# A change to a kernel

A Trainium2 kernel in raw Bass. Each change is traced through the code before it is run; then its result is given, and at the end why.

## The inputs

From the reference program:

~~~python
D_MODEL = 1024
BATCH = 1
SEQ = 512
DEPTH = 2
LRU_WIDTH = D_MODEL
LRU_BLOCKS = 8
LRU_BLOCK = LRU_WIDTH // LRU_BLOCKS
CONV_WIDTH = 4
LRU_C = 8.0
FOX_HEADS = 16
FOX_HEAD_DIM = D_MODEL // FOX_HEADS
FOX_WIDTH = FOX_HEADS * FOX_HEAD_DIM
FOX_BLOCK = 128
MLSTM_HEADS = 8
MLSTM_HEAD_DIM = D_MODEL // MLSTM_HEADS
MLSTM_WIDTH = MLSTM_HEADS * MLSTM_HEAD_DIM
MLSTM_CHUNK = 64
N_BRANCHES = 3
PEER_HEADS = 8
PEER_TOPK = 16
N_KEYS = 128
N_EXPERTS = N_KEYS * N_KEYS
PEER_QDIM = 256
PEER_HALF = PEER_QDIM // 2
PEER_BLOCK = 64
NORM_EPS = 1e-6
IN_SIZES = (LRU_WIDTH, 3 * FOX_WIDTH, FOX_HEADS, 3 * MLSTM_WIDTH, 2 * MLSTM_HEADS, MLSTM_WIDTH, N_BRANCHES * D_MODEL)
IN_COLS = LRU_WIDTH + 3 * FOX_WIDTH + FOX_HEADS + 3 * MLSTM_WIDTH + 2 * MLSTM_HEADS + MLSTM_WIDTH + N_BRANCHES * D_MODEL
kernel_name = 'hybrid_rglru_fox_mlstm_peer'
~~~

The reference program's inputs, by name, type and shape:

~~~text
x: float32 [1, 512, 1024]
norm1_w: float32 [2, 1024]
w_in: float32 [2, 1024, 11296]
lru_conv_w: float32 [2, 4, 1024]
lru_conv_b: float32 [2, 1024]
lru_wa: float32 [2, 8, 128, 128]
lru_ba: float32 [2, 1024]
lru_wx: float32 [2, 8, 128, 128]
lru_bx: float32 [2, 1024]
lru_lambda: float32 [2, 1024]
fox_fgate_b: float32 [2, 16]
mlstm_igate_b: float32 [2, 8]
mlstm_fgate_b: float32 [2, 8]
mlstm_norm_w: float32 [2, 1024]
merge_gate_b: float32 [2, 3072]
w_br_lru: float32 [2, 1024, 1024]
w_br_fox: float32 [2, 1024, 1024]
w_br_mlstm: float32 [2, 1024, 1024]
w_out: float32 [2, 1024, 1024]
norm2_w: float32 [2, 1024]
peer_wq: float32 [2, 1024, 2048]
peer_subkeys1: float32 [2, 128, 128]
peer_subkeys2: float32 [2, 128, 128]
peer_u: float32 [2, 16384, 1024]
peer_v: float32 [2, 16384, 1024]
final_norm_w: float32 [1024]
~~~

## The kernel

This version passes the check below. Parts that the changes do not touch are left out, as marked.

~~~python
from contextlib import ExitStack
from itertools import chain
import concourse.bass as bass
from concourse import mybir
import numpy as np
F32 = mybir.dt.float32
F32R = mybir.dt.float32r
I32 = mybir.dt.int32
U32 = mybir.dt.uint32
ALU = mybir.AluOpType
ACT = mybir.ActivationFunctionType
AX = mybir.AxisListType
ds = bass.ds
P = 128
SEQ = 512
# ... lines 16 to 20 left out
FOX_H, FOX_D = 16, 64
ML_H, ML_D = 8, 128
# ... lines 23 to 34 left out
NROW = ML_H + FOX_H
# ... lines 36 to 40 left out
NCHUNK = N_KEYS
# ... lines 42 to 45 left out
KEPT = 2
SPILLED = NCHUNK // 4 - KEPT
# ... lines 48 to 76 left out
class Count:
    def __init__(self, sem, plan, credit=0):
        self.sem, self.plan, self.credit, self.start = sem, plan, credit, {}
        n = 0
        for phase, (iters, per) in plan.items():
            self.start[phase] = n
            n += iters * per
        self.total = n
    def at(self, L, phase, i, n):
        return L * self.total + i * self.plan[phase][1] + (self.start[phase] + n + self.credit)
# ... lines 87 to 120 left out
def build(nc, x_in, w_stream, w_lru, pvec, nrows, fnorm, u_tab, v_tab, out):
    g_spill = nc.dram_tensor("g_spill", (NCHUNK // 4, P, 4 * ND), F32).ap()
    w_spill = nc.dram_tensor("w_spill", (NB, P, NCHUNK * WB), F32).ap()
    with ExitStack() as ctx:
        def sb(name, shape, dt=F32):
            return ctx.enter_context(nc.sbuf_tensor(name, shape, dt))
        def sem(name):
            return ctx.enter_context(nc.semaphore(name))
        bank = [ctx.enter_context(nc.psum_tensor(f"bank{b}", [P, SEQ], F32)) for b in range(2)]
# ... lines 130 to 133 left out
        vg = sb("vg", [P, 2 * KC, SEQ])
        hn_at = nc.sbuf_base
        hn = sb("hn", [P, TT, D])
        big_at = nc.sbuf_base
        big = sb("big", [P, 2 * KC, SEQ])
        att_at = nc.sbuf_base
        att = sb("att", [P, 8192])
# ... lines 141 to 143 left out
        x = sb("x", [P, TT, D])
# ... lines 145 to 150 left out
        xT = sb("xT", [P, KC, SEQ], F32R)
        junk = nc.alloc_sbuf_tensor_at("junk", [P, KC, SEQ], F32, offset=xT_at)
        w_hi = [sb(f"w_hi{b}", [P, D], F32R) for b in range(2)]
        w_lo = [sb(f"w_lo{b}", [P, D], F32R) for b in range(2)]
        ring = [sb(f"ring{s}", [P, D]) for s in range(4)]
        pv = sb("pv", [P, PV_KEPT])
        nwb = sb("nwb", [P, D])
        yT = big[:, 0:KC, :]
        merged = big[:, KC:2 * KC, :]
        bflat = big[:, :, :].rearrange("p a n -> p (a n)")
# ... lines 161 to 171 stand in the diff
        iota_i = sb("iota_i", [P, TOPK], I32)
        iota_f = sb("iota_f", [P, TOPK])
        stat = sb("stat", [P, 6, TT])
        nwc = sb("nwc", [P, 2, KC])
        hb = sb("hb", [P, 5 * KC])
        nsp = sb("nsp", [P, KC])
        hnw = sb("hnw", [P, KC])
        lp = sb("lp", [P, 3, KC])
        first_expert = sb("first_expert", [P, 1])
        iota_k = sb("iota_k", [P, N_KEYS])
        iota_ki = sb("iota_ki", [P, N_KEYS], I32)
        rows = og[0:NROW, 0:5, :]
        cum = og[0:NROW, 5, :]
        g_row = og[0:ML_H, 6, :]
        G_row = og[0:ML_H, 7, :]
# ... lines 187 to 194 stand in the diff
        f_row = floor[0:NROW, 0, :]
        i_row = floor[0:ML_H, 1, :]
        pickw = floor[:, 0, 0:P]
        lruw = att[:, 6656:6656 + 8 * P].rearrange("p (s g n) -> p s g n", s=4, g=2)
        wgate = att[:, 7680:7680 + KC * GATES]
        gt = [att[:, 6656 + j * SEQ:6656 + (j + 1) * SEQ] for j in range(2)]
        mtmp = att[:, 7680:7680 + SEQ]
# ... lines 202 to 205 left out
        TH = qk
        sc = att[:, 0:1024].rearrange("p (a n) -> p a n", a=2)
        pr = att[:, 1024:2048].rearrange("p (a n) -> p a n", a=2)
        pT = att[:, 2048:3072].rearrange("p (a n) -> p a n", a=2)
        cb = att[:, 3072:4096].rearrange("p (a n) -> p a n", a=2)
        ytok = att[:, 4096:4608].rearrange("p (t n) -> p t n", t=TT)
        nmax, rsum, rinv = (floor[:, 0, 16 * n:16 * n + 16] for n in range(3))
        E = att[:, 0:4096].rearrange("p (a s n) -> p a s n", a=2, s=4)
        gb = att[:, 4096:4608]
        gdm = att[:, 4608:5120].rearrange("p (s n) -> p s n", s=4)
        em = att[:, 5120:6144].rearrange("p (a n) -> p a n", a=2)
        hh = att[:, 6144:7168].rearrange("p (a n) -> p a n", a=2)
        sq = att[:, 7168:8192].rearrange("p (a n) -> p a n", a=2)
# ... lines 219 to 231 left out
        eqb = att[:, 1024:2048]
        tv = att[:, 2048:2176].rearrange("p (h n) -> p h n", h=PEER_H)
        pick = att[:, 2432:2816].rearrange("p (a k) -> p a k", a=3)
        e1, e2, wts = (pick[:, n, :] for n in range(3))
        wts_s = att[:, 2816:2944]
        actv = att[:, 2944:3072]
        gact = att[:, 3072:3200]
        coef = att[:, 3200:3328]
        ssum = att[:, 3328:3336]
        posu = att[:, 3336:3464].bitcast(U32)
        vflat = vg[:, :, :].rearrange("p a n -> p (a n)")
        wst_at = [vflat[:, 4096:8192], att[:, 4096:8192]]
# ... lines 244 to 246 left out
        hot = [qk[:, 2 * b:2 * b + 2, :].rearrange("p z (t n) -> p z t n", n=N_KEYS) for b in range(2)]
# ... lines 248 to 254 left out
        gin = [qk[:, :, :].rearrange("p a n -> p (a n)")[:, 0:4 * ND].rearrange("p (s n) -> p s n", s=4),
               bflat[:, 0:4 * ND].rearrange("p (s n) -> p s n", s=4)]
        cf = [att[:, n * ND:(n + 1) * ND] for n in range(2)]
# ... lines 258 to 262 left out
        def dcol(buf, at):
            return buf[:, ds(at, 1)]
        subk = pcol("sub", 0, 2 * P).rearrange("p (a n) -> p a n", a=2)
        x_loaded = sem("x_loaded")
# ... lines 267 to 272 stand in the diff
        lruw_ready = sem("lruw_ready")
        w_ready = [sem(f"w_ready{s}") for s in range(4)]
        proj_done = sem("proj_done")
        g_ready = [sem(f"g_ready{q}") for q in range(NG)]
        g_stored = [sem(f"g_stored{s}") for s in range(4)]
# ... lines 278 to 286 left out
        drained_sem = [sem(f"drained{b}") for b in range(8)]
        drained = [Count(drained_sem[s], {p: (n, 1) for p, n in DRAINS.items()}, 1) for s in range(4)]
        work = [dict(N1=(1, 1), G=(1, int(b == 0)), LRU=(2, 2), COLS=(1, int(b == 3)),
                     FQ=(4, (8, 8, 16, 22)[b]), MQ=(4, (4, 4, 6, 6)[b]), N2=(1, 1), WQ=(4, 1),
# ... lines 291 to 314 left out
        y_hi_ready = Count(sem("y_hi_ready"), dict(LRU=(2, 1), FQ=(4, 2), MQ=(4, 1), MC=(4, 1)))
        y_lo_ready = Count(sem("y_lo_ready"), dict(LRU=(1, 2), FQ=(4, 1), MQ=(4, 1), MC=(4, 1)))
# ... lines 317 to 324 left out
        la_ready = Count(sem("la_ready"), dict(LRU=(2, 1)))
        ea_ready = Count(sem("ea_ready"), dict(LRU=(2, 2)))
        q_ready = Count(sem("q_ready"), dict(LRU=(2, 1)))
# ... lines 328 to 334 stand in the diff
        gdm_ready = Count(sem("gdm_ready"), dict(MQ=(4, 2)))
        dec_ready = Count(sem("dec_ready"), dict(MQ=(4, 8)))
        wts_ready = Count(sem("wts_ready"), dict(MQ=(4, 8)))
# ... lines 338 to 358 left out
        dve_step = Count(sem("dve_step"), dict(
            P=(1, 17), GE=(1, 1), LRU=(1, 32), G=(1, 22), FQ=(4, 16), MQ=(4, 6),
            WQ=(3, 82)))
# ... lines 362 to 365 left out
        def stand(eng):
            eng.sem_inc(waits_taken, 1)
# ... lines 368 to 379 left out
        def drnd(L, phase, i):
            return L * NDRAIN + i + DRAIN0[phase]
# ... lines 382 to 389 left out
        def _(sp):
# ... lines 391 to 416 left out
            def store_gelu(L, i, s):
                sp.wait_ge(drained_sem[s], drnd(L, "UE", i) + 2)
                sp.dma_start(g_spill[ds(i, 1), :, s * ND:(s + 1) * ND].rearrange("o p n -> (o p) n"), gst[s])\
                    .then_inc(g_stored[s], 16)
# ... lines 421 to 423 left out
            def load_weights(i, q):
                sp.dma_start(win[q].rearrange("p b i t -> p b (i t)"),
                             w_spill[0:NB - 1, :, ds(4 * WB * i, 4 * WB)].rearrange("b p n -> p b n")).then_inc(w_loaded[q], 16)
            with sp.Fori(0, DEPTH) as L:
# ... lines 428 to 474 left out
                for s in range(2):
                    sp.wait_ge(split_ready.sem, split_ready.at(L, "UE", ROUNDS["UE"] - 1, s + 3))
                    load_value(L, SPILLED + 1, s)
# ... lines 478 to 480 left out
                for s in range(2, 4):
                    sp.wait_ge(proj_done, slots_done(L, "VE", 1, s - 3))
                    load_value(L, SPILLED + 1, s)
                for s in range(4):
                    sp.wait_ge(g_stored[s], 16 * SPILLED * (L + 1) + 16)
                stand(sp)
# ... lines 487 to 506 left out
        def _(pool):
            nc.gpsimd.memset(ident[:, :], 0.0).then_inc(pool_step, 1)
            nc.gpsimd.memset(mask_q[:, :], 0.0).then_inc(pool_step, 1)
            nc.gpsimd.memset(mask_k[:, :], 0.0).then_inc(pool_step, 1)
            nc.gpsimd.memset(ones[:, :], 1.0).then_inc(pool_step, 1)
# ... lines 512 to 518 stand in the diff
                                    base=0, pattern=[[-1, P]], channel_multiplier=1).then_inc(consts_ready, 1)
            nc.gpsimd.affine_select(out=mask_k[:, :], in_=mask_k[:, :], compare_op=ALU.is_ge, fill=-NEG,
                                    base=0, pattern=[[1, P]], channel_multiplier=-1).then_inc(consts_ready, 1)
# ... lines 522 to 531 stand in the diff
                stand(pool)
                nc.gpsimd.indirect_dma_start(
                    out=grow[n % NG], out_offset=None, in_=table,
# ... lines 535 to 544 left out
            def split_parts(b, src, n, L, ph, i, k):
                stand(pool)
                nc.gpsimd.tensor_tensor(w_hi[b][:, 0:n], src, ones[:, 0:1].to_broadcast([P, n]), ALU.mult)\
# ... lines 548 to 557 left out
                    pool.wait_ge(proj_done, slots_done(L, ph, i, s - 1))
                    split_parts(s % 2, ring[s][:, :], D, L, ph, i, s)
            def split_rounds(L, ph):
# ... lines 561 to 566 stand in the diff
                split_round(L, "LRU", 0, (0,))
                pool.wait_ge(filled[4].sem, filled[4].at(L, "G", 0, 1))
                stand(pool)
# ... lines 570 to 577 stand in the diff
                forget_rows(0)
                split_rounds(L, "FV")
                split_rounds(L, "MA")
                with pool.Fori(0, 3) as i:
                    split_round(L, "FQ", i)
                    pool.wait_ge(filled[7].sem, filled[7].at(L, "FQ", i, LAST_C + 1))
                    stand(pool)
                    forget_rows(i + 1)
                split_rounds(L, "MV")
# ... lines 587 to 594 stand in the diff
                stand(pool)
                gate_rows(0)
                split_round(L, "MQ", 0, (2, 3))
                for i in range(1, 4):
                    pool.wait_ge(filled[6].sem, sums(filled, L, f"G{i - 1}1"))
                    pool.wait_ge(filled[7].sem, sums(filled, L, f"M{i - 1}1"))
                    stand(pool)
# ... lines 602 to 627 left out
        def _(pe):
            for b in range(8):
                pe.sem_inc(drained_sem[b], 1)
            pe.wait_ge(consts_ready, 5)
# ... lines 632 to 679 left out
            def project(L, ph, i, s, x, order=None):
                pe.wait_ge(split_ready.sem, split_ready.at(L, ph, i, s + 1))
                pe.wait_ge(drained_sem[s], drnd(L, ph, i) + 1)
# ... lines 683 to 685 left out
            def project_beside(L, ph, i, x, step, slots=range(4)):
                for s in slots:
                    pe.wait_ge(split_ready.sem, split_ready.at(L, ph, i, s + 1))
                    pe.wait_ge(drained_sem[s], drnd(L, ph, i) + 1)
# ... lines 690 to 698 left out
            def tokens_beside(L, ph, i, hi, lo, step):
                for s in range(4):
                    pe.wait_ge(split_ready.sem, split_ready.at(L, ph, i, s + 1))
                    n = 0
                    for t in range(TT):
                        if s == 0:
                            pe.wait_ge(drained_sem[t], drnd(L, ph, i) + 1)
# ... lines 706 to 716 left out
            def project_tokens(L, ph, i, hi, lo):
                for s in range(4):
# ... lines 719 to 721 left out
                    for t in range(TT):
                        if s == 0:
                            pe.wait_ge(drained_sem[t], drnd(L, ph, i) + 1)
# ... lines 725 to 748 left out
            with pe.Fori(0, DEPTH) as L:
# ... lines 750 to 754 left out
                def gate_products(i, slots=range(4)):
                    pe.wait_ge(lruw_ready, 32 * L + (16 * i + 16))
                    for s in slots:
                        pe.wait_ge(drained_sem[s], drnd(L, "LRU", i) + 2)
# ... lines 759 to 776 left out
                merge(L, "MA", y_hi_lru, ("LRU", 0, 2))
                pe.wait_ge(rows_ready.sem, rows_ready.at(L, "G", 0, 3))
                fill_wait(7, L, "COLS", 0, 0)
                stand(pe)
                for t in range(TT):
                    mm = nc.tensor.transpose(bank[7][:, t * ML_H:(t + 1) * ML_H], g_row[:, t * P:(t + 1) * P],
# ... lines 783 to 789 stand in the diff
                        beside = tokens_beside(L, "MV", 0, of_tile(xT), xl_of_tile, 2)
                    pe.wait_ge(sel_ready.sem, sel_ready.at(L, "FQ", i, 1))
                    n6 = n7 = 0
                    for (kind, u), dense in zip(fox_steps(), fox_beside()):
                        t, h = u % 4, u // 4
                        b = 4 + u % 2
# ... lines 796 to 802 stand in the diff
                        elif kind == "S":
                            pp, hp = h // 2, h % 2
                            if u in (0, 8):
# ... lines 806 to 814 stand in the diff
                            fill_wait(6, L, "FQ", i, n6)
                            for kb in range(t + 1):
                                mm = nc.tensor.transpose(bank[6][:, kb * P:(kb + 1) * P],
                                                         pr[:, u % 2, kb * P:(kb + 1) * P], ident[:, :])
                            mm.then_inc(filled[6].sem, 1)
                            n6 += 1
                        elif kind == "V":
                            pe.wait_ge(drained_sem[6], drained[6].at(L, "FQ", i, u + 1))
                            fill_wait(7, L, "FQ", i, n7)
                            for kb in range(t + 1):
                                mm = nc.tensor.matmul(bank[7][:, 0:FOX_D], pT[:, u % 2, kb * P:(kb + 1) * P],
                                                      v_sb[:, kb, ds(4 * FOX_D * i + FOX_D * h, FOX_D)],
# ... lines 827 to 829 left out
                        else:
                            fill_wait(7, L, "FQ", i, n7)
                            for tt in range(TT):
                                mm = nc.tensor.transpose(bank[7][:, tt * P:(tt + 1) * P], ytok[:, tt, :], ident[:, :])
# ... lines 834 to 839 left out
                merge(L, "MB", y_hi, ("FQ", 3, 1))
# ... lines 841 to 844 left out
                    pe.wait_ge(drained_sem[FILL[name]], sums(drained, L, name) - 1)
                def spread(i, p):
                    def one(name, at):
# ... lines 848 to 854 stand in the diff
                def scores_of(i, p):
                    for s in (2 * p, 2 * p + 1):
                        pe.wait_ge(drained_sem[s], drnd(L, "MQ", i) + 2)
                    for s in range(TT):
                        b = 4 + s % 2
                        fill_wait(b, L, "MQ", i, 2 * p + s // 2)
                        nc.tensor.matmul(bank[b][:, 0:SEQ - s * P], qk[:, 2 * p + 1, s * P:(s + 1) * P],
                                         qk[:, 2 * p, s * P:SEQ], start=True, stop=True)\
# ... lines 863 to 870 left out
                                pe.wait_ge(wts_ready.sem, wts_ready.at(L, "MQ", i, 4 * p + s + 1))
# ... lines 872 to 877 left out
                    pe.wait_ge(ready.sem, ready.at(L, "MQ", i, p + 1))
                    sum_wait(name)
                    nc.tensor.matmul(bank[b][:, :], inv[:, :], src[:, p, :], start=True, stop=True)\
                        .then_inc(filled[b].sem, 1)
# ... lines 882 to 888 stand in the diff
                for i in range(4):
                    if i < 3:
                        beside = project_beside(L, "MQ", i + 1, x_parts(xl_mix), 6)
# ... lines 892 to 902 left out
                    dense()
                    mean(i, 0, f"h{i}0", hh, h_ready)
# ... lines 905 to 911 stand in the diff
                    mean(i, 1, f"h{i}1", hh, h_ready)
                    dense()
# ... lines 914 to 923 left out
                def last_heads():
                    def terms(s, chunks):
                        parts = y_parts(y_hi)
                        for c in chunks:
                            for w, part in ((w_hi, 0), (w_lo, 0), (w_hi, 1)):
                                mm = nc.tensor.matmul(bank[s][:, :], w[s % 2][:, c * P:(c + 1) * P], parts(c)[part],
                                                      start=(c == 0 and w is w_hi and part == 0), stop=(c == KC - 1 and part == 1))
                        return mm
                    pe.wait_ge(y_lo_ready.sem, y_lo_ready.at(L, "MQ", 2, 1))
                    for s in range(2, 4):
                        pe.wait_ge(split_ready.sem, split_ready.at(L, "MC", 0, s + 1))
                        pe.wait_ge(drained_sem[s], drnd(L, "MC", 0) + 1)
                        terms(s, range(KC - 2))
                    pe.wait_ge(y_lo_ready.sem, y_lo_ready.at(L, "MQ", 3, 1))
                    for s in range(2, 4):
                        terms(s, (KC - 2,))
                    pe.wait_ge(y7_lo_ready.sem, y7_lo_ready.at(L, "MQ", 0, 1))
# ... lines 941 to 943 left out
                stand(pe)
# ... lines 945 to 954 left out
                with pe.Fori(0, 4) as i:
                    for s in range(4):
                        project(L, "WQ", i, s, query_parts, (0, 2, 4, 6, 1, 3, 5, 7) if s == 0 else None)
                    for s in range(4):
                        pe.wait_ge(drained_sem[s], drnd(L, "WQ", i) + 2)
# ... lines 960 to 966 left out
                def experts(i, s):
                    pe.wait_ge(hi_done.sem, hi_done.at(L, "UE", i, s + 1))
                    pe.wait_ge(drained_sem[(s + 2) % 4], drnd(L, "UE", i) + 1 + s // 2)
# ... lines 970 to 979 left out
                for s in range(2):
                    pe.wait_ge(drained_sem[s], drnd(L, "UE", 0) + 1)
# ... lines 982 to 1011 left out
                for s in range(4):
                    pe.wait_ge(drained_sem[s], drnd(L, "ACC", 0) + 1)
# ... lines 1014 to 1034 left out
                def last_values(i, s):
# ... lines 1036 to 1038 left out
                    for t in range(DENSE):
                        cols = slice(t * P, t * P + P)
                        terms = ((ch, w_hi), (cl, w_hi), (ch, w_lo))
                        for n, (cc, w) in enumerate(terms):
# ... lines 1043 to 1051 left out
                stand(pe)
# ... lines 1053 to 1056 left out
                    expert_values(last, s, False, False)
                last_values(last, 3)
        @block.scalar
# ... lines 1060 to 1065 stand in the diff
                nc.scalar.activation(junk[:, 2 * t + h, :], x[:, t, h * SEQ:(h + 1) * SEQ], ACT.Square, scale=D ** -0.5,
                                     accum_out=stat[:, 4 + h, t:t + 1]).then_inc(square_done.sem, 1)
            def square(ph, t):
# ... lines 1069 to 1071 left out
            def token_factors(L, ph, there):
# ... lines 1073 to 1076 left out
                for k, t in enumerate(TILES[ph]):
# ... lines 1078 to 1082 left out
            def values_there(L):
                def wait(t):
                    for b in ((4, 5), (6, 7), (0, 1), (2, 3))[t]:
                        act.wait_ge(drained_sem[b], drained[b].at(L, "N1", 0, 0))
                    stand(act)
                return wait
            def evac_norm(L, ph):
                act.wait_ge(nwc_loaded, 80 * L + 80)
                for c, b in enumerate(TURN_BANK[ph]):
                    act.wait_ge(xt_filled.sem, xt_filled.at(L, ph, 0, c + 1))
                    nc.scalar.activation(xT[:, c, :], bank[b][:, :], ACT.Copy, scale=nwc[:, int(ph == "N2"), c:c + 1])\
# ... lines 1094 to 1096 left out
            def values(L, ph, i):
                proj_wait(L, ph, i, 3)
                for t in range(TT):
                    nc.scalar.copy(v_sb[:, t, i * SEQ:(i + 1) * SEQ], bank[t][:, :]).then_inc(drained_sem[t], 1)
            def lru_high(L, i):
                act.wait_ge(lru_done.sem, lru_done.at(L, "LRU", i, 1))
                nc.scalar.copy(y_hi_lru[:, 4 * i:4 * i + 4, :], yT[:, 4 * i:4 * i + 4, :]).then_inc(y_hi_ready.sem, 1)
            def gate(L, ph, branch, i, j):
                proj_wait(L, ph, i, j)
                act.wait_ge(drained_sem[2 + j], drnd(L, ph, i) + 1)
                nc.scalar.activation(gt[j], bank[j][:, :], ACT.Tanh, scale=0.5,
                                     bias=dcol(hb, 2 * i + (2 * KC + branch * KC + j)))\
                    .then_inc(drained_sem[j], 1)
            def merge_gates(L, ph, branch, begun=0):
                with act.Fori(begun, 4) as i:
                    for j in range(2):
                        gate(L, ph, branch, i, j)
                    if ph == "MC":
                        act.wait_ge(merged_ready.sem, merged_ready.at(L, "MC", i, 2))
                        nc.scalar.copy(m_hi[:, ds(2 * i, 2), :], merged[:, ds(2 * i, 2), :]).then_inc(y_hi_ready.sem, 1)
            with act.Fori(0, DEPTH) as L:
                act.wait_ge(layer_done.sem, layer_done.at(L, "L", 0, 0))
# ... lines 1119 to 1132 left out
                def exponential(ph, tile):
                    act.wait_ge(zexp_in.sem, zexp_in.at(L, ph, 0, 1))
                    nc.scalar.activation(tile, tile, ACT.Exp).then_inc(zexp_out.sem, 1)
# ... lines 1136 to 1144 stand in the diff
                    nc.scalar.activation(xc[i][:, s, :], bank[s][:, :], ACT.Identity, scale=pcol("conv_w", (CONV - 1) * KC + k),
                                         bias=pcol("conv_b", k)).then_inc(tap_ready.sem, 1)
                def lru_gates(i, slots):
                    for s in slots:
                        for g in range(2):
                            b = 4 + 2 * (s % 2) + g
                            act.wait_ge(filled[b].sem, filled[b].at(L, "LRU", i, s // 2 + 1))
                            nc.scalar.activation((TI[i] if g else R)[:, s, :], bank[b][:, :], ACT.Tanh, scale=0.5,
# ... lines 1153 to 1162 left out
                def decay_root(i):
                    act.wait_ge(q_ready.sem, q_ready.at(L, "LRU", i, 1))
                    nc.scalar.activation(TH[:, :, :], TH[:, :, :], ACT.Sqrt, scale=-0.25).then_inc(sq_ready.sem, 1)
# ... lines 1166 to 1198 left out
                for i in range(4):
                    n7 = beside = 0
                    todo = []
                    for (kind, u), dense in zip(fox_steps(), fox_beside()):
# ... lines 1203 to 1206 left out
                        if kind == "C":
                            act.wait_ge(filled[7].sem, filled[7].at(L, "FQ", i, n7 + 1))
                            nc.scalar.copy(cb[:, u % 2, :], bank[7][:, :]).then_inc(drained_sem[7], 1)
                            n7 += 1
                        if kind == "T":
                            act.wait_ge(filled[6].sem, filled[6].at(L, "FQ", i, u + 1))
                            nc.scalar.copy(pT[:, u % 2, 0:n], bank[6][:, 0:n]).then_inc(drained_sem[6], 1)
                        if kind == "V":
                            act.wait_ge(filled[7].sem, filled[7].at(L, "FQ", i, n7 + 1))
                            act.wait_ge(rinv_ready.sem, rinv_ready.at(L, "FQ", i, u + 1))
# ... lines 1217 to 1220 left out
                        if kind == "Y":
                            act.wait_ge(filled[7].sem, filled[7].at(L, "FQ", i, n7 + 1))
                            nc.scalar.copy(yT[:, 2 * i + u, :], bank[7][:, :]).then_inc(drained_sem[7], 1)
                            n7 += 1
                            act.wait_ge(drained_sem[7], drained[7].at(L, "FQ", i, n7))
                            nc.scalar.copy(y_hi[:, ds(2 * i + u, 1), :], yT[:, ds(2 * i + u, 1), :])\
                                .then_inc(y_hi_ready.sem, 1)
                        if todo and (kind == "V" or (kind == "T" and u == 0) or (kind == "S" and u < 2)):
                            e = todo.pop(0)
                            ne = (e % 4 + 1) * P
                            act.wait_ge(srow_ready.sem, srow_ready.at(L, "FQ", i, e + 1))
# ... lines 1232 to 1252 left out
                def decay_row(i, p):
                    act.wait_ge(filled[6].sem, sums(filled, L, f"G{i}{p}"))
                    if p:
                        act.wait_ge(dec_ready.sem, dec_ready.at(L, "MQ", i, TT))
                    nc.scalar.copy(gb, bank[6][:, :]).then_inc(drained_sem[6], 1)
                def decays(i, p):
                    act.wait_ge(drained_sem[6], sums(drained, L, f"G{i}{p}"))
                    act.wait_ge(gdm_ready.sem, gdm_ready.at(L, "MQ", i, p + 1))
                    for k in range(TT):
                        gs = gcol[:, k, 2 * i + p:2 * i + p + 1]
                        if k < TT - 1:
                            nc.scalar.activation(E[:, p, k, P:SEQ - k * P], gb[:, (k + 1) * P:], ACT.Exp,
                                                 scale=-1.0, bias=gs)
                        nc.scalar.activation(E[:, p, k, 0:P], gdm[:, k, :], ACT.Exp, scale=-1.0, bias=gs)\
                            .then_inc(dec_ready.sem, 1)
                def floors(i, p):
# ... lines 1269 to 1271 left out
                    nc.scalar.activation(floor[:, p, :], bank[7][:, :], ACT.Exp, scale=-1.0).then_inc(drained_sem[7], 1)
                def numerator(i, p):
                    act.wait_ge(filled[6].sem, sums(filled, L, f"num{i}{p}"))
                    act.wait_ge(ml_y.sem, ml_y.at(L, "MQ", i, p) - 1)
                    nc.scalar.copy(hh[:, p, :], bank[6][:, :]).then_inc(drained_sem[6], 1)
# ... lines 1277 to 1283 left out
                    act.wait_ge(hc_ready.sem, hc_ready.at(L, "MQ", i, p + 1))
# ... lines 1285 to 1288 left out
                def high_part(i):
                    act.wait_ge(ml_y.sem, ml_y.at(L, "MQ", i, 2))
                    nc.scalar.copy(y_hi[:, 2 * i:2 * i + 2, :], yT[:, 2 * i:2 * i + 2, :]).then_inc(y_hi_ready.sem, 1)
# ... lines 1292 to 1323 left out
                act.wait_ge(ml_y.sem, ml_y.at(L, "MQ", 3, 1))
                nc.scalar.copy(y_hi[:, 6, :], yT[:, 6, :]).then_inc(y_hi_ready.sem, 1)
                act.wait_ge(ml_y.sem, ml_y.at(L, "MQ", 3, 2))
                nc.scalar.copy(y_hi[:, 7, :], yT[:, 7, :]).then_inc(y7_hi_ready.sem, 1)
                merge_gates(L, "MC", 2)
                for t in range(TT):
                    act.wait_ge(drained_sem[t], drnd(L, "OUT", 0) + 2)
                    square_half(t, 0)
                def out_there(t):
                    act.wait_ge(drained_sem[t], drnd(L, "OUT", 1) + 2)
# ... lines 1334 to 1338 left out
                with act.Fori(0, 4) as i:
                    for s in range(4):
                        proj_wait(L, "WQ", i, s)
                        nc.scalar.copy(qk[:, s, :], bank[s][:, :]).then_inc(drained_sem[s], 1)
# ... lines 1343 to 1351 left out
                def expert_high(i, s):
                    act.wait_ge(turned.sem, turned.at(L, "UE", i, s + 1))
                    act.wait_ge(proj_done, slots_done(L, "UE", i, s - 1))
                    nc.scalar.copy(w_hi[s % 2][:, :], ring[2 + s % 2][:, :]).then_inc(hi_done.sem, 1)
                def value_high(i, s, later=1):
                    act.wait_ge(w_ready[s], loaded(L, "VE", i))
                    act.wait_ge(proj_done, slots_done(L, "VE", i, s - 1))
                    nc.scalar.copy(w_hi[s % 2][:, :], value_rows[later][s]).then_inc(vhi_done.sem, 1)
                def gelu_of(i, s):
# ... lines 1361 to 1363 left out
                    else:
                        act.wait_ge(g_stored[s], 16 * (L * SPILLED + i) + 16)
# ... lines 1366 to 1374 left out
                def scale_hot(k, s):
                    b, at = s % 2, 16 * (k % 8) + 4 * s
                    act.wait_ge(ones_ready.sem, ones_ready.at(L, "UW", k, s + 1))
                    for j in range(4):
                        ins = nc.scalar.activation(hot1[b][:, j, :], hot1[b][:, j, :], ACT.Copy,
                                                   scale=pickw[:, at + j:at + j + 1])
# ... lines 1381 to 1413 left out
                def coef_high(i, s):
                    act.wait_ge(cf_ready.sem, cf_ready.at(L, "VE", i, s + 1))
                    act.wait_ge(proj_done, slots_done(L, "VE", i, s - 1))
                    nc.scalar.copy(ch[s % 2][:, :], cf[s % 2]).then_inc(ch_ready.sem, 1)
# ... lines 1418 to 1430 left out
        def _(dve):
# ... lines 1432 to 1451 left out
            def diagonal(L, k):
                t = TILES["N1"][k]
                V.tensor_scalar(scaled_id[t], ident[:, :], stat[:, 3, t:t + 1], None, ALU.mult).then_inc(diag_ready.sem, 1)
# ... lines 1455 to 1498 left out
            def merge_round(L, ph, i):
                for j in range(2):
                    dve.wait_ge(proj_done, slots_done(L, ph, i, 3 + j))
                    dve.wait_ge(drained_sem[j], drnd(L, ph, i) + 2)
# ... lines 1503 to 1506 left out
                    V.scalar_tensor_tensor(out=to, in0=gt[j], scalar=1.0, in1=bank[2 + j][:, :],
                                           op0=ALU.add, op1=ALU.mult).then_inc(drained_sem[2 + j], 1)
                    if ph != "MA":
                        dve.wait_ge(drained_sem[2 + j], drnd(L, ph, i) + 2)
                        V.tensor_tensor(dst, dst, mtmp, ALU.add).then_inc(merged_ready.sem, 1)
# ... lines 1512 to 1520 left out
            dve.wait_ge(consts_ready, 5)
            token_factors(0, lambda k: None)
            with dve.Fori(0, DEPTH) as L:
# ... lines 1524 to 1532 left out
                dve.wait_ge(zexp_out.sem, zexp_out.at(L, "P", 0, 1))
# ... lines 1534 to 1560 left out
                def decay(i):
# ... lines 1562 to 1571 left out
                    for s in range(4):
                        dve.wait_ge(drained_sem[s], drnd(L, "LRU", i) + 2)
# ... lines 1574 to 1620 left out
                def gate_sums():
# ... lines 1622 to 1630 left out
                    c.step(V.scalar_tensor_tensor(out=rows[:, 0, :], in0=rows[:, 4, :], scalar=-2.0, in1=f_row,
                                                  op0=ALU.mult, op1=ALU.add))
                    c.wait()
                    yield
                    c.step(V.tensor_tensor_scan(cum, ones[0:NROW, 0:1].to_broadcast([NROW, SEQ]), rows[:, 0, :], 0.0, ALU.mult, ALU.add))
# ... lines 1636 to 1638 left out
                    c.step(V.tensor_tensor(g_row, i_row, cum[0:ML_H, :], ALU.subtract))
# ... lines 1640 to 1642 left out
                    c.wait()
                    yield
                    c.step(V.tensor_tensor(m_row, G_row, cum[0:ML_H, :], ALU.add))
# ... lines 1646 to 1651 stand in the diff
                    c.wait()
                    for at, n, row in split_rows:
                        V.tensor_tensor(row_parts[at:at + n, 1, :], row, row_parts[at:at + n, 0, :].bitcast(F32), ALU.subtract)\
# ... lines 1655 to 1659 left out
                for i, pieces in enumerate((10, 10, 5)):
                    if i == 0:
                        next(row_work)
                    merge_round(L, "MA", i)
# ... lines 1664 to 1667 left out
                merge_round(L, "MA", 3)
                with dve.Fori(0, 4) as i:
                    c = Chain(dve, dve_step, L, "FQ", i)
# ... lines 1671 to 1677 left out
                    for u in range(17):
                        if u < 16:
                            t, h = u % 4, u // 4
                            b, n = 4 + u % 2, (u % 4 + 1) * P
                            if t == 0:
                                dve.wait_ge(drained_sem[7], drained[7].at(L, "FQ", i, n7["C", h]))
                            dve.wait_ge(filled[b].sem, filled[b].at(L, "FQ", i, u // 2 + 1))
                            dve.wait_ge(prob_ready.sem, prob_ready.at(L, "FQ", i, u) - 1)
                            V.tensor_tensor(sc[:, u % 2, 0:n], bank[b][:, 0:n], cb[:, h % 2, 0:n], ALU.subtract)\
                                .then_inc(drained_sem[b], 1)
                            dve.wait_ge(drained_sem[b], drained[b].at(L, "FQ", i, u // 2 + 1))
# ... lines 1689 to 1693 left out
                        if u >= 1:
                            dve.wait_ge(prob_ready.sem, prob_ready.at(L, "FQ", i, u))
# ... lines 1696 to 1700 left out
                with dve.Fori(0, 2) as i:
                    for s in range(4):
                        dve.wait_ge(drained_sem[s], drnd(L, "MO", i) + 2)
                        V.tensor_scalar(og[:, 4 * i + s, :], og[:, 4 * i + s, :], 1.0, dcol(hnw, 4 * i + s),
                                        ALU.add, ALU.mult).then_inc(og_done.sem, 1)
# ... lines 1706 to 1716 left out
                        dve.wait_ge(filled[b].sem, filled[b].at(L, "MQ", i, 2 * p + s // 2 + 1))
                        dve.wait_ge(dec_ready.sem, dec_ready.at(L, "MQ", i, 4 * p + s + 1))
                        V.tensor_tensor(E[:, p, s, 0:n], bank[b][:, 0:n], E[:, p, s, 0:n], ALU.mult)\
                            .then_inc(drained_sem[b], 1)
                        dve.wait_ge(drained_sem[b], drained[b].at(L, "MQ", i, 2 * p + s // 2 + 1))
# ... lines 1722 to 1735 left out
                def variance(i, p):
                    dve.wait_ge(filled[7].sem, summed(filled, "q", p, i))
                    dve.wait_ge(dsq_ready.sem, dsq_ready.at(L, "MQ", i, p + 1))
                    V.tensor_tensor(em[:, p, :], bank[7][:, :], em[:, p, :], ALU.add).then_inc(drained_sem[7], 1)
# ... lines 1740 to 1743 left out
                        dve.wait_ge(dev_ready.sem, dev_ready.at(L, "MQ", i, p + 1))
# ... lines 1745 to 1775 left out
                    dve.wait_ge(y_hi_ready.sem, y_hi_ready.at(L, "MQ", 3, 1))
                    V.tensor_tensor(y_lo[:, 6, :], yT[:, 6, :], y_hi[:, 6, :].bitcast(F32), ALU.subtract)\
                        .then_inc(y_lo_ready.sem, 1)
                    dve.wait_ge(y7_hi_ready.sem, y7_hi_ready.at(L, "MQ", 0, 1))
# ... lines 1780 to 1797 left out
                for t in range(TT):
                    dve.wait_ge(drained_sem[t], drnd(L, "OUT", 0) + 2)
# ... lines 1800 to 1855 left out
                def choose(t, w):
# ... lines 1857 to 1872 left out
                    for part in range(2):
# ... lines 1874 to 1908 left out
                        if sparse:
                            c.step(V.tensor_scalar(e2[:, ks], e2[:, ks], first_expert[:, :], None, ALU.add))
                            c.wait()
                            V.scalar_tensor_tensor(out=eidx[:, ks], in0=e1[:, ks], scalar=float(N_KEYS), in1=e2[:, ks],
                                                   op0=ALU.mult, op1=ALU.add).then_inc(eidx_ready.sem, 1)
                        yield
                    w3 = w.rearrange("p (h n) -> p h n", h=PEER_H)
                    V.tensor_tensor(w3, tv, tv[:, :, 0:1].to_broadcast(small), ALU.subtract).then_inc(wsm_in.sem, 1)
# ... lines 1917 to 1946 left out
                for s in range(2, 4):
                    dve.wait_ge(drained_sem[s], drnd(L, "UE", 0) + 1)
# ... lines 1949 to 2008 left out
                def coefs(i, s):
                    q = i % 4
                    if i < KEPT:
                        dve.wait_ge(drained_sem[s], drnd(L, "UE", SPILLED + i) + 2)
                    else:
                        dve.wait_ge(g_loaded[i % 2], 16 * (L * (SPILLED // 2) + i // 2))
# ... lines 2015 to 2052 left out
                def residual(k):
# ... lines 2054 to 2058 left out
                    for h in range(2):
                        b = (4, 5, 6, 7, 0, 1)[2 * t + h]
                        xs = x[:, t, SEQ * h:SEQ * h + SEQ]
                        V.tensor_tensor(xs, bank[b][:, :], xs, ALU.add).then_inc(drained_sem[b], 1)
# ... lines 2063 to 2115 left out
    for L in range(DEPTH):
# ... lines 2117 to 2145 left out
~~~

## The check

Each version is built for the chip and then run in the instruction-level simulator with its race detector on. The run must end, and the outputs must be finite and agree with the reference within bounds. A version can fail by a data race, a semaphore race, a deadlock, NaN or inf, wrong values, a read of memory that it has not written, or a refusal by the build. The simulator fills memory that was never written with NaN and refuses most reads of bytes that still belong to an earlier tile.

## Change 1, to the kernel above

~~~diff
--- before.py
+++ after.py
@@ -161,11 +161,15 @@
         v_sb = vg[:, 0:KC, :].rearrange("p (t a) c -> p t (a c)", t=TT)
         og = vg[:, KC:2 * KC, :]
         qk = sb("qk", [P, 4, SEQ])
-        fox_qk = [att[:, 4608:4608 + 4 * SEQ].rearrange("p (a n) -> p a n", a=4), qk]
+        fox_more = sb("fox_more", [P, 2, SEQ])
+        fox_proj = [att[:, 4608:4608 + 4 * SEQ].rearrange("p (a n) -> p a n", a=4), qk]
+        fox_second = [fox_more, att[:, 6656:6656 + 2 * SEQ].rearrange("p (a n) -> p a n", a=2)]
+        fox_q = [[[fox_proj[z][:, 2 * pp, :], fox_second[z][:, pp, :]] for pp in range(2)] for z in range(2)]
+        fox_k = [[fox_proj[z][:, 2 * pp + 1, :] for pp in range(2)] for z in range(2)]
         ident = sb("ident", [P, P])
         scaled_id = [hn[:, t, D - P:D] for t in range(TT)]
         ones = sb("ones", [P, P])
-        head_hot = sb("head_hot", [64 + ML_H, ML_H])
+        q_scale = sb("q_scale", [P, 2])
         inv = sb("inv", [P, P])
         mask_q = sb("mask_q", [P, P])
         mask_k = sb("mask_k", [P, P])
@@ -187,8 +191,8 @@
         m_row = og[0:ML_H, 2, :]
         G_AT, M_AT = 32, 64
         row_parts_at = nc.sbuf_base
-        row_parts = sb("row_parts", [M_AT + ML_H, 2, SEQ], F32R)
-        sel = sb("sel", [M_AT + ML_H, 4, P], F32R)
+        row_parts = sb("row_parts", [P, 2, SEQ], F32R)
+        sel = sb("sel", [P, 4, P], F32R)
         gst_all = nc.alloc_sbuf_tensor_at("gst", [P, 4 * ND], F32, offset=row_parts_at)
         gcol = sb("gcol", [P, TT, ML_H])
         floor = sb("floor", [P, 2, SEQ])
@@ -267,6 +271,7 @@
         fnw_loaded = sem("fnw_loaded")
         consts_ready = sem("consts_ready")
         pool_step = sem("pool_step")
+        rows_clear = sem("rows_clear")
         params_ready = sem("params_ready")
         wgate_ready = sem("wgate_ready")
         nw_loaded = sem("nw_loaded")
@@ -328,7 +333,7 @@
         sq_ready = Count(sem("sq_ready"), dict(LRU=(2, 1)))
         lru_done = Count(sem("lru_done"), dict(LRU=(2, 1)), 1)
         merged_ready = Count(sem("merged_ready"), dict(MB=(4, 2), MC=(4, 2)), 1)
-        sel_ready = Count(sem("sel_ready"), dict(FQ=(4, 1), MQ=(4, 1)))
+        sel_ready = Count(sem("sel_ready"), dict(FQ=(4, 1), MQ=(4, 2)))
         srow_ready = Count(sem("srow_ready"), dict(FQ=(4, 16)))
         prob_ready = Count(sem("prob_ready"), dict(FQ=(4, 16)), 2)
         rinv_ready = Count(sem("rinv_ready"), dict(FQ=(4, 16)))
@@ -512,7 +517,8 @@
             nc.gpsimd.memset(inv[:, :], 1.0 / P).then_inc(pool_step, 1)
             nc.gpsimd.iota(iota_i[:, :], pattern=[[1, TOPK]], base=0, channel_multiplier=0).then_inc(pool_step, 1)
             nc.gpsimd.iota(iota_ki[:, :], pattern=[[1, N_KEYS]], base=0, channel_multiplier=0).then_inc(pool_step, 1)
-            pool.wait_ge(pool_step, 7)
+            nc.gpsimd.memset(q_scale[:, :], FOX_D ** -0.5).then_inc(pool_step, 1)
+            pool.wait_ge(pool_step, 8)
             nc.gpsimd.affine_select(out=ident[:, :], in_=ident[:, :], compare_op=ALU.not_equal, fill=1.0,
                                     base=0, pattern=[[-1, P]], channel_multiplier=1).then_inc(consts_ready, 1)
             nc.gpsimd.affine_select(out=mask_q[:, :], in_=mask_q[:, :], compare_op=ALU.is_ge, fill=NEG,
@@ -522,10 +528,11 @@
             nc.gpsimd.tensor_copy(iota_f[:, :], iota_i[:, :]).then_inc(consts_ready, 1)
             nc.gpsimd.tensor_copy(iota_k[:, :], iota_ki[:, :]).then_inc(consts_ready, 1)
             pool.wait_ge(consts_ready, 5)
-            nc.gpsimd.tensor_tensor(head_hot[:, :], ident[0:M_AT + ML_H, G_AT:G_AT + ML_H],
-                                    ident[0:M_AT + ML_H, M_AT:M_AT + ML_H], ALU.add).then_inc(pool_step, 1)
-            pool.wait_ge(pool_step, 8)
-            pool.wait_ge(consts_ready, 5)
+            nc.gpsimd.affine_select(out=q_scale[:, 0:1], in_=q_scale[:, 0:1], compare_op=ALU.is_ge, fill=0.0,
+                                    base=FOX_D - 1, pattern=[[0, 1]], channel_multiplier=-1).then_inc(pool_step, 1)
+            nc.gpsimd.affine_select(out=q_scale[:, 1:2], in_=q_scale[:, 1:2], compare_op=ALU.is_ge, fill=0.0,
+                                    base=-FOX_D, pattern=[[0, 1]], channel_multiplier=1).then_inc(pool_step, 1)
+            pool.wait_ge(pool_step, 10)
             def gather(L, table, n):
                 if n >= NG:
                     pool.wait_ge(g_used.sem, g_used.at(L, "U", 0, n - NG + 1))
@@ -561,6 +568,10 @@
                 with pool.Fori(0, ROUNDS[ph]) as i:
                     split_round(L, ph, i)
             with pool.Fori(0, DEPTH) as L:
+                for s in range(4):
+                    pool.wait_ge(g_stored[s], 16 * SPILLED * L + 16)
+                stand(pool)
+                nc.gpsimd.memset(row_parts[:, :, :].bitcast(F32), 0.0).then_inc(rows_clear, 1)
                 pool.wait_ge(wgate_ready, 16 * L + 16)
                 pool.wait_ge(proj_done, slots_done(L, "LRU", 0, 0))
                 split_parts(1, wgate, KC * GATES, L, "G", 0, 0)
@@ -570,8 +581,8 @@
                 split_round(L, "LRU", 0, (1, 2, 3))
                 split_round(L, "LRU", 1)
                 def forget_rows(i):
-                    nc.gpsimd.tensor_copy(sel[0:NROW, :, :], ident[0:NROW, ds(4 * i + ML_H, 4)]
-                                          .unsqueeze(2).to_broadcast([NROW, 4, P])).then_inc(sel_ready.sem, 1)
+                    nc.gpsimd.tensor_copy(sel[:, :, :], ident[:, ds(4 * i + ML_H, 4)]
+                                          .unsqueeze(2).to_broadcast([P, 4, P])).then_inc(sel_ready.sem, 1)
                 split_round(L, "FZ", 0)
                 pool.wait_ge(xt_filled.sem, xt_filled.at(L, "N1", 0, 1))
                 stand(pool)
@@ -587,8 +598,9 @@
                 split_rounds(L, "MB")
                 split_rounds(L, "MO")
                 def gate_rows(i):
-                    nc.gpsimd.tensor_copy(sel[:, 0:2, :], head_hot[:, ds(2 * i, 2)]
-                                          .unsqueeze(2).to_broadcast([M_AT + ML_H, 2, P])).then_inc(sel_ready.sem, 1)
+                    for n, at in enumerate((G_AT, M_AT)):
+                        nc.gpsimd.tensor_copy(sel[:, 2 * n:2 * n + 2, :], ident[:, at + 2 * i:at + 2 * i + 2]
+                                              .unsqueeze(2).to_broadcast([P, 2, P])).then_inc(sel_ready.sem, 1)
                 split_round(L, "MQ", 0, (0, 1))
                 pool.wait_ge(filled[7].sem, filled[7].at(L, "MQ", 0, 0))
                 pool.wait_ge(filled[6].sem, filled[6].at(L, "MQ", 0, 0))
@@ -783,7 +795,6 @@
                                              ident[0:ML_H, 0:ML_H])
                 mm.then_inc(filled[7].sem, 1)
                 for i in range(4):
-                    fq = fox_qk[i % 2]
                     if i < 3:
                         beside = project_beside(L, "FQ", i, x_parts(xl_mix), 2)
                     else:
@@ -796,7 +807,7 @@
                         if kind == "C":
                             fill_wait(7, L, "FQ", i, n7)
                             for part in range(2):
-                                mm = nc.tensor.matmul(bank[7][:, :], sel[0:NROW, u, :], row_parts[0:NROW, part, :],
+                                mm = nc.tensor.matmul(bank[7][:, :], sel[:, u, :], row_parts[:, part, :],
                                                       start=(part == 0), stop=(part == 1))
                             mm.then_inc(filled[7].sem, 1)
                             n7 += 1
@@ -806,9 +817,8 @@
                                 for s in (2 * pp, 2 * pp + 1):
                                     pe.wait_ge(drained_sem[s], drnd(L, *fox_round(i)) + 2)
                             fill_wait(b, L, "FQ", i, u // 2)
-                            rowsel = slice(FOX_D * hp, FOX_D * hp + FOX_D)
-                            nc.tensor.matmul(bank[b][:, 0:(t + 1) * P], fq[rowsel, 2 * pp, t * P:(t + 1) * P],
-                                             fq[rowsel, 2 * pp + 1, 0:(t + 1) * P], start=True, stop=True)\
+                            nc.tensor.matmul(bank[b][:, 0:(t + 1) * P], fox_q[i % 2][pp][hp][:, t * P:(t + 1) * P],
+                                             fox_k[i % 2][pp][:, 0:(t + 1) * P], start=True, stop=True)\
                                 .then_inc(filled[b].sem, 1)
                         elif kind == "T":
                             pe.wait_ge(prob_ready.sem, prob_ready.at(L, "FQ", i, u + 1))
@@ -848,7 +858,7 @@
                         b = FILL[name]
                         sum_wait(name)
                         for part in range(2):
-                            mm = nc.tensor.matmul(bank[b][:, :], sel[at:at + ML_H, p, :], row_parts[at:at + ML_H, part, :],
+                            mm = nc.tensor.matmul(bank[b][:, :], sel[:, 2 * (at == M_AT) + p, :], row_parts[:, part, :],
                                                   start=(part == 0), stop=(part == 1))
                         mm.then_inc(filled[b].sem, 1)
                     return (lambda: one(f"G{i}{p}", G_AT)), (lambda: one(f"M{i}{p}", M_AT))
@@ -882,7 +892,7 @@
                 for s in range(4):
                     project(L, "MQ", 0, s, x_parts(xl_mix))
                     if s == 1:
-                        pe.wait_ge(sel_ready.sem, sel_ready.at(L, "MQ", 0, 1))
+                        pe.wait_ge(sel_ready.sem, sel_ready.at(L, "MQ", 0, 2))
                     if s in (1, 2):
                         for one in spread(0, s - 1):
                             one()
@@ -905,7 +915,7 @@
                     num_den(i, 1)
                     dense()
                     if i < 3:
-                        pe.wait_ge(sel_ready.sem, sel_ready.at(L, "MQ", i + 1, 1))
+                        pe.wait_ge(sel_ready.sem, sel_ready.at(L, "MQ", i + 1, 2))
                         spread(i + 1, 0)[0]()
                     dense()
                     mean(i, 0, f"q{i}0", sq, hsq_ready)
@@ -1060,6 +1070,7 @@
         def _(act):
             act.sem_inc(prob_ready.sem, 2)
             act.wait_ge(x_loaded, 16)
+            act.wait_ge(pool_step, 10)
             for stored in g_stored + w_stored:
                 act.sem_inc(stored, 16)
             def square_half(t, h):
@@ -1136,9 +1147,14 @@
                 exponential("P", lp[:, 0, :])
                 def fox_query_key(i, s):
                     proj_wait(L, *fox_round(i), s)
-                    nc.scalar.activation(fox_qk[i % 2][:, s, :], bank[s][:, :], ACT.Copy,
-                                         scale=FOX_D ** -0.5 if s % 2 == 0 else 1.0)\
-                        .then_inc(drained_sem[s], 1)
+                    if s % 2:
+                        nc.scalar.copy(fox_k[i % 2][s // 2], bank[s][:, :]).then_inc(drained_sem[s], 1)
+                    else:
+                        if i == 1:
+                            act.wait_ge(drained_sem[2 + s // 2], drnd(L, "MA", 3) + 2)
+                        nc.scalar.activation(fox_q[i % 2][s // 2][0], bank[s][:, :], ACT.Copy, scale=q_scale[:, 0:1])
+                        nc.scalar.activation(fox_q[i % 2][s // 2][1], bank[s][:, :], ACT.Copy, scale=q_scale[:, 1:2])\
+                            .then_inc(drained_sem[s], 1)
                 def last_tap(i, s):
                     k = 4 * i + s
                     proj_wait(L, "LRU", i, s)
@@ -1646,6 +1662,7 @@
                     c.wait()
                     yield
                     split_rows = ((0, NROW, cum), (G_AT, ML_H, G_row), (M_AT, ML_H, m_row))
+                    dve.wait_ge(rows_clear, L + 1)
                     for at, n, row in split_rows:
                         c.step(V.tensor_copy(row_parts[at:at + n, 0, :], row))
                         yield
~~~

### Trace

1. Hunks in order.
- Allocation: `fox_more` [P,2,SEQ] is new; `fox_second[1]` = `att[:, 6656:7680]`; `fox_q`, `fox_k` views; `head_hot` gives way to `q_scale` [P,2].
- `row_parts` and `sel` grow from 72 to 128 partitions; `gst_all` still starts at `row_parts_at`.
- New semaphore `rows_clear`.
- `sel_ready` MQ goes from 1 to 2 per round.
- Pool: `q_scale` memset, `pool_step` wait 8.
- Pool: two `affine_select` on `q_scale`, wait 10; the `head_hot` add and a repeated `consts_ready` wait are removed.
- Pool, per layer: `g_stored` waits, `stand`, memset of `row_parts` through `bitcast(F32)`.
- `forget_rows` and `gate_rows` write all of `sel` from `ident`.
- PE: "C", "S" and `spread` matmuls contract over 128 partitions; `sel_ready` waits become 2.
- Act: waits for `pool_step` 10; `fox_query_key` writes two masked query copies.
- DVE: waits for `rows_clear` ≥ L+1 before the `row_parts` copies.

2. Space. Bytes per partition are reserved on all 128 partitions, so `row_parts` (4096 B) and `sel` (2048 B) do not grow. `fox_more` adds 2·512·4 = 4096 B, `q_scale` 8 B, and `head_hot` frees 32 B. The total cannot be formed: lines 141 to 143, 145 to 150 and others are left out.

3. `pool_step`. Four memsets, `inv`, two iotas make 7; the `q_scale` memset makes 8, the constant of the wait. The two selects bring 10. No increment beyond 8 is issued before `pool.wait_ge(pool_step, 8)`, so 8 and 10 are both totals. Act's `wait_ge(pool_step, 10)` precedes every read of `q_scale`. The removed second `consts_ready` wait repeated the one that stays.

4. `q_scale` values. The `mask_k` line (`channel_multiplier=-1`, pattern step 1, `is_ge`) has the form value = base + multiplier·p + step·j, filled where the test fails. Column 0: 63 − p ≥ 0 keeps 0.125 on partitions 0 to 63. Column 1: p − 64 ≥ 0 keeps partitions 64 to 127. The columns are disjoint elements. `fox_q[..][hp]` is thus the scaled query with the other head zeroed, and the 128-row product with the full key equals the old `rowsel` product.

5. The `row_parts` memset and `gst`. Can it overwrite a tile still being stored? Act adds a credit of 16 to each `g_stored`; SP ends layer L at `16 * SPILLED * (L + 1) + 16`. Pool waits for `16 * SPILLED * L + 16`: 16 at L=0, 16·SPILLED+16 at L=1, the value SP awaited at the end of layer 0. All spill DMAs have landed by then. The kept chunks (`i < KEPT` in `coefs`) wait on `drained_sem[s]` at rounds SPILLED+i and have no store; where `gelu_of` writes them is in lines 1361 to 1374, left out. Pool also reaches the top of L=1 only after its layer-0 work, whose tail is left out too.

6. Does `g_stored` reach 16 at L=0 without a cycle? Act now waits for `pool_step` 10 before the credit. Pool makes those ten increments in its prologue, waiting only on itself, and only then waits for `g_stored`. The order is pool prologue, Act credit, pool memset: no cycle. The value 16 can come only from the credit, since the first `store_gelu` follows UE, which needs pool's later splits.

7. `rows_clear`: one increment per layer, attached to the memset; DVE waits for 1, then 2, before `tensor_copy(row_parts[at:at + n, 0, :], row)`. PE reads after `rows_ready`, raised by DVE after that wait, so partitions 24–31, 40–63 and 72–127 hold zeros when read. The second increment comes a layer later, after pool waits that hang on PE work behind `rows_ready`.

8. Legality of the memset. `row_parts` is declared `F32R` and feeds matmuls. Its printed writers (`tensor_copy`, `tensor_tensor`) write it as F32R, and the pattern `w_hi`/`y_hi` shows F32R destinations being rounded on write. The new line writes it as `bitcast(F32)`, which is an ordinary fp32 memset into SBUF on GpSimd, 4-byte aligned. Whether the build demands an F32R-typed writer for bytes an F32R matmul reads, the Trainium skill does not say; the printed lines show no refusal.

9. `sel`. `forget_rows(i)` copies `ident` columns 4i+8 to 4i+11: i=0 gives 8–11, i=3 gives 20–23, rows of `cum` below NROW=24. All 128 partitions are written before PE's `sel_ready` wait. `sel` lies 4096 B past `row_parts_at` and is rewritten whole each layer. `gate_rows(i)`: slots 0:2 take columns 32+2i, slots 2:4 take 64+2i; i=3 gives 38–39 and 70–71. PE reads slot `2 * (at == M_AT) + p`, picking G row or M row of head 2i+p. `sel_ready` gives 4+8 = 12 per layer; `at(L,"MQ",0,2)` = 12L+6, and i=3 gives 12L+12; both copies are needed to reach each value. Slots 2:4 were last read by FQ "C" matmuls, covered by `filled[7].at(L, "MQ", 0, 0)`; later rounds wait for `G{i-1}1` and `M{i-1}1`, the last-issued readers, and the Trainium skill page "PSUM — Partial Sum Buffer" states that matmuls complete in program order.

10. `fox_second[1]` aliases. `att[:, 6656:7680]` is exactly `gt[0]`, `gt[1]`, and `lruw`. `fox_proj[0]` ends at 4608+2048 = 6656; `mtmp` and `wgate` start at 7680. Act writes there at i=1 and i=3. Can DVE still be reading `gt`? For s=0 the target is `gt[0]`, read by the `scalar_tensor_tensor` that increments `drained_sem[2]`; for s=2 `gt[1]` and `drained_sem[3]`. The wait `drained_sem[2 + s // 2] ≥ drnd(L,"MA",3) + 2` matches `merge_round`'s own "+ 2" value for that increment, and rounds 0 to 2 precede it. This closes the write after read. Earlier Act writes of `gt` precede those DVE reads. `lruw` readers are PE gate products, ahead of the projection that `proj_wait` awaits.

11. Reuse at i=2 (`fox_more`) and i=3. The write follows `proj_wait` on round i's projection, which PE issues beside round i−1, after all "S" matmuls of round i−2; in-order matmul completion orders it. After FQ, MB gates rewrite `gt` behind `proj_wait(L,"MB",..)`, which follows round 3's scores on PE. The next `lruw` load is Act's, lines left out, and was already ordered against `gt` use in MC.

12. The two activations. Both read `bank[s]` on one engine and write different tiles; only the second increments `drained_sem[s]`. PE reads both after that increment. The "PSUM — Partial Sum Buffer" page calls the ScalarE queue strict FIFO; the existing `decays` uses an increment on the later of two independent activations, and there is no read-after-write between this pair. Counts per round stay one per bank.

13. Weighing. No printed line shows a fault. Open points are the extra 4 KiB, the F32-typed memset, and the kept chunks at L=1. The riskiest new access is Act's write into `gt`'s bytes, closed by `act.wait_ge(drained_sem[2 + s // 2], drnd(L, "MA", 3) + 2)`. The version is expected to pass.

Verdict before the run: it passes the check (chance of passing: 62 in 100).

### Result

The version passed the check. It also gave the right result on a Trainium2 chip.

## Why change 1 passed

A near version read memory that it had not written, or went out of bounds:

~~~text
RuntimeError: Attempt to read data for sbuf tensor row_parts (id: 50) accessed memory that's potentially conflicting with
  - gst_58 (line 196, 
~~~

From that version to this one:

~~~diff
--- before.py
+++ after.py
@@ -272,4 +272,5 @@
         consts_ready = sem("consts_ready")
         pool_step = sem("pool_step")
+        rows_clear = sem("rows_clear")
         params_ready = sem("params_ready")
         wgate_ready = sem("wgate_ready")
@@ -518,6 +519,5 @@
             nc.gpsimd.iota(iota_ki[:, :], pattern=[[1, N_KEYS]], base=0, channel_multiplier=0).then_inc(pool_step, 1)
             nc.gpsimd.memset(q_scale[:, :], FOX_D ** -0.5).then_inc(pool_step, 1)
-            nc.gpsimd.memset(row_parts[:, :, :].bitcast(F32), 0.0).then_inc(pool_step, 1)
-            pool.wait_ge(pool_step, 9)
+            pool.wait_ge(pool_step, 8)
             nc.gpsimd.affine_select(out=ident[:, :], in_=ident[:, :], compare_op=ALU.not_equal, fill=1.0,
                                     base=0, pattern=[[-1, P]], channel_multiplier=1).then_inc(consts_ready, 1)
@@ -533,5 +533,5 @@
             nc.gpsimd.affine_select(out=q_scale[:, 1:2], in_=q_scale[:, 1:2], compare_op=ALU.is_ge, fill=0.0,
                                     base=-FOX_D, pattern=[[0, 1]], channel_multiplier=1).then_inc(pool_step, 1)
-            pool.wait_ge(pool_step, 11)
+            pool.wait_ge(pool_step, 10)
             def gather(L, table, n):
                 if n >= NG:
@@ -569,4 +569,8 @@
                     split_round(L, ph, i)
             with pool.Fori(0, DEPTH) as L:
+                for s in range(4):
+                    pool.wait_ge(g_stored[s], 16 * SPILLED * L + 16)
+                stand(pool)
+                nc.gpsimd.memset(row_parts[:, :, :].bitcast(F32), 0.0).then_inc(rows_clear, 1)
                 pool.wait_ge(wgate_ready, 16 * L + 16)
                 pool.wait_ge(proj_done, slots_done(L, "LRU", 0, 0))
@@ -1067,5 +1071,5 @@
             act.sem_inc(prob_ready.sem, 2)
             act.wait_ge(x_loaded, 16)
-            act.wait_ge(pool_step, 11)
+            act.wait_ge(pool_step, 10)
             for stored in g_stored + w_stored:
                 act.sem_inc(stored, 16)
@@ -1659,4 +1663,5 @@
                     yield
                     split_rows = ((0, NROW, cum), (G_AT, ML_H, G_row), (M_AT, ML_H, m_row))
+                    dve.wait_ge(rows_clear, L + 1)
                     for at, n, row in split_rows:
                         c.step(V.tensor_copy(row_parts[at:at + n, 0, :], row))
~~~

The weakest place is the widened read `row_parts[:, part, :]`. The "C" and `spread` matmuls now read all 128 partitions, while `split_rows` rewrites only partitions 0–23, 32–39 and 64–71, which is 40 of 128. The other 88 must come from the memset. The code decides the case: `gst_all` is allocated at `offset=row_parts_at`, so the expert phase of each layer writes `gst` over those bytes. The simulator refuses most reads of bytes that still belong to another tile.

The near version cleared `row_parts` once, in the pool prologue. That serves the first layer only. Its message names `row_parts` against `gst_58`; the reader is not named, but it is likely a 128-partition matmul at L=1. The kernel before the change has the same alias, and was protected by slices such as `row_parts[0:NROW, part, :]`, which read only rows that DVE rewrites each layer.

This version moves the memset inside `pool.Fori(0, DEPTH)`. `pool.wait_ge(g_stored[s], 16 * SPILLED * L + 16)` holds it until the previous layer's spills have landed. `dve.wait_ge(rows_clear, L + 1)` keeps it from zeroing the fresh rows. On a chip, leftover finite `gst` values would meet zeros of `sel` and likely do no harm unless inf or NaN (not run).

The trace in hindsight. Steps 5 and 7 decided it: the `g_stored` wait orders the memset after the spills, and `rows_clear` leaves partitions 24–31, 40–63 and 72–127 zero for the wide matmuls. The trace did not state that `gst` makes a per-layer clear necessary.

Steps 2, 5 and 11 rested on left-out lines. Step 7 named `rows_ready` as raised by DVE after the wait, though that increment is not printed. Step 12 leaned on ScalarE queue order, which the cited page states as FIFO, not as completion order.

The result settles that the added `fox_more` and `q_scale` fit, that the build accepts the `bitcast(F32)` memset, and that the detector reports no race.

To carry over. When a change widens an operand to partitions that its writers do not fill, check whether another tensor is allocated over those bytes inside the loop. If so, and the kernel relies on a clear of the whole operand, that clear must recur on every trip, after the other tensor's last use and before the partial writes; keeping the reads sliced to the rows that the writers fill, as the kernel before the change did, needs no clear.
